# Hand-off from layer norm to the next matmul input: last four feature tiles moved to Pool with the conv buffer as staging, tile 1's modulation moved to DVE, block list and semaphore counts adjusted

A Trainium2 kernel in raw Bass, reviewed for correctness before it was run.

## The reference

~~~python
import jax, jax.numpy as jnp
from jax import lax
import numpy as np
D_MODEL = 2048
BATCH = 1
SEQ = 256
DEPTH = 2
N_MIXERS = 2
N_HEADS = 16
HEAD_DIM = D_MODEL // N_HEADS
D_FF = 4 * D_MODEL
CONV_WIDTH = 3
Q_BLOCK = 128
N_ATTN_LAYERS = (DEPTH + 1) // 2
N_CONV_LAYERS = DEPTH // 2
N_MOD = 6
DEEPNORM_ALPHA = (2.0 * DEPTH) ** 0.25
DEEPNORM_BETA = (8.0 * DEPTH) ** -0.25
LN_EPS = 1e-5
MOD_INIT_SCALE = 0.1
kernel_name = "hybrid_stickbreak_shortconv_deepnorm_adaln"
def layer_norm(x, g, b):
    xf = x.astype(jnp.float32)
    mu = jnp.mean(xf, axis=-1, keepdims=True)
    xc = xf - mu
    var = jnp.mean(xc * xc, axis=-1, keepdims=True)
    y = xc * lax.rsqrt(var + LN_EPS)
    return (y * g.astype(jnp.float32) + b.astype(jnp.float32)).astype(x.dtype)
def stick_breaking_attention(h, w_qkv, w_o):
    bsz, seq, _ = h.shape
    qkv = h @ w_qkv
    q, k, v = jnp.split(qkv, 3, axis=-1)
    q = q.reshape(bsz, seq, N_HEADS, HEAD_DIM)
    k = k.reshape(bsz, seq, N_HEADS, HEAD_DIM)
    v = v.reshape(bsz, seq, N_HEADS, HEAD_DIM)
    scale = HEAD_DIM ** -0.5
    outs = []
    for blk in range(seq // Q_BLOCK):
        start = blk * Q_BLOCK
        end = start + Q_BLOCK
        qb = q[:, start:end].astype(jnp.float32)
        kb = k[:, :end].astype(jnp.float32)
        vb = v[:, :end].astype(jnp.float32)
        z = jnp.einsum('bqhd,bkhd->bhqk', qb, kb) * scale
        t_idx = start + jnp.arange(Q_BLOCK)[:, None]
        s_idx = jnp.arange(end)[None, :]
        causal = s_idx < t_idx
        log_beta = jax.nn.log_sigmoid(z)
        log_1m = jnp.where(causal, jax.nn.log_sigmoid(-z), 0.0)
        log_stick = lax.cumsum(log_1m, axis=3, reverse=True) - log_1m
        a = jnp.where(causal, jnp.exp(log_beta + log_stick), 0.0)
        outs.append(jnp.einsum('bhqk,bkhd->bqhd', a, vb))
    o = jnp.concatenate(outs, axis=1).reshape(bsz, seq, D_MODEL).astype(h.dtype)
    return o @ w_o
def short_conv_mixer(h, w_in, conv_w, conv_b, w_out):
    bcu = h @ w_in
    b_gate, c_gate, u = jnp.split(bcu, 3, axis=-1)
    gated = c_gate * u
    y = lax.conv_general_dilated(
        gated, conv_w[:, None, :].astype(gated.dtype),
        window_strides=(1,), padding=[(CONV_WIDTH - 1, 0)],
        dimension_numbers=('NWC', 'WIO', 'NWC'),
        feature_group_count=D_MODEL) + conv_b
    return (b_gate * y) @ w_out
def sq_relu_mlp(h, w1, b1, w2, b2):
    return jnp.square(jax.nn.relu(h @ w1 + b1)) @ w2 + b2
def setup_inputs(seed: int = 0) -> dict:
    key = jax.random.key(seed)
    ks = jax.random.split(key, 20)
    d, f = D_MODEL, D_FF
    nrm = jax.random.normal
    x = nrm(ks[0], (BATCH, SEQ, d), jnp.float32)
    c = nrm(ks[1], (BATCH, d), jnp.float32)
    mod_w = nrm(ks[2], (DEPTH, d, N_MOD * d), jnp.float32) * (d ** -0.5) * MOD_INIT_SCALE
    mod_b = nrm(ks[3], (DEPTH, N_MOD * d), jnp.float32) * 0.01
    ln_g = 1.0 + 0.02 * nrm(ks[4], (DEPTH, 2, d), jnp.float32)
    ln_b = 0.02 * nrm(ks[5], (DEPTH, 2, d), jnp.float32)
    v_col_scale = jnp.concatenate([jnp.ones((2 * d,), jnp.float32),
                                   jnp.full((d,), DEEPNORM_BETA, jnp.float32)])
    attn_w_qkv = nrm(ks[6], (N_ATTN_LAYERS, d, 3 * d), jnp.float32) * (d ** -0.5) * v_col_scale
    attn_w_o = nrm(ks[7], (N_ATTN_LAYERS, d, d), jnp.float32) * (d ** -0.5) * DEEPNORM_BETA
    conv_w_in = nrm(ks[8], (N_CONV_LAYERS, d, 3 * d), jnp.float32) * (d ** -0.5)
    conv_w = nrm(ks[9], (N_CONV_LAYERS, CONV_WIDTH, d), jnp.float32) * (CONV_WIDTH ** -0.5)
    conv_b = nrm(ks[10], (N_CONV_LAYERS, d), jnp.float32) * 0.01
    conv_w_out = nrm(ks[11], (N_CONV_LAYERS, d, d), jnp.float32) * (d ** -0.5) * DEEPNORM_BETA
    mlp_w1 = nrm(ks[12], (DEPTH, d, f), jnp.float32) * (d ** -0.5) * DEEPNORM_BETA
    mlp_b1 = nrm(ks[13], (DEPTH, f), jnp.float32) * 0.01
    mlp_w2 = nrm(ks[14], (DEPTH, f, d), jnp.float32) * (f ** -0.5) * DEEPNORM_BETA
    mlp_b2 = nrm(ks[15], (DEPTH, d), jnp.float32) * 0.01
    return {"x": x, "c": c, "mod_w": mod_w, "mod_b": mod_b, "ln_g": ln_g, "ln_b": ln_b,
            "attn_w_qkv": attn_w_qkv, "attn_w_o": attn_w_o,
            "conv_w_in": conv_w_in, "conv_w": conv_w, "conv_b": conv_b, "conv_w_out": conv_w_out,
            "mlp_w1": mlp_w1, "mlp_b1": mlp_b1, "mlp_w2": mlp_w2, "mlp_b2": mlp_b2}
def reference(x, c, mod_w, mod_b, ln_g, ln_b, attn_w_qkv, attn_w_o,
              conv_w_in, conv_w, conv_b, conv_w_out, mlp_w1, mlp_b1, mlp_w2, mlp_b2):
    cond = jax.nn.silu(c)
    for i in range(DEPTH):
        mod = (cond @ mod_w[i] + mod_b[i])[:, None, :]
        sh_m, sc_m, g_m, sh_f, sc_f, g_f = jnp.split(mod, N_MOD, axis=-1)
        h = x * (1.0 + sc_m) + sh_m
        if i % N_MIXERS == 0:
            j = i // N_MIXERS
            y = stick_breaking_attention(h, attn_w_qkv[j], attn_w_o[j])
        else:
            j = i // N_MIXERS
            y = short_conv_mixer(h, conv_w_in[j], conv_w[j], conv_b[j], conv_w_out[j])
        x = layer_norm(DEEPNORM_ALPHA * x + (1.0 + g_m) * y, ln_g[i, 0], ln_b[i, 0])
        h = x * (1.0 + sc_f) + sh_f
        y = sq_relu_mlp(h, mlp_w1[i], mlp_b1[i], mlp_w2[i], mlp_b2[i])
        x = layer_norm(DEEPNORM_ALPHA * x + (1.0 + g_f) * y, ln_g[i, 1], ln_b[i, 1])
    return x
_drawn_inputs = setup_inputs
def setup_inputs(seed=0):
    import zlib
    import numpy as np
    out = dict(_drawn_inputs(seed))
    spreads = {}
    factors = {'mod_b': 5.646, 'conv_b': 8.0, 'mlp_b1': 8.0, 'mlp_b2': 5.372}
    for name, (base, spread) in spreads.items():
        noise = np.random.default_rng([zlib.crc32(name.encode()), seed]).standard_normal(out[name].shape)
        drawn = base * np.exp(spread * noise) if base else spread * noise
        out[name] = __import__('jax').numpy.asarray(drawn.astype(out[name].dtype))
    for name, factor in factors.items():
        out[name] = (out[name] * factor).astype(out[name].dtype)
    return out
~~~

## The kernel before

This version passed the check below.

Parts that the change does not touch are left out, as marked.

~~~python
from contextlib import ExitStack
import numpy as np
import concourse.bass as bass
from concourse import mybir
F32 = mybir.dt.float32
F32R = mybir.dt.float32r
ALU = mybir.AluOpType
ACT = mybir.ActivationFunctionType
ds = bass.ds
P = 128
CREDIT_RAW = 8
CREDIT_SPLIT = 4
CREDIT_BANKS = 2
CREDIT_STAGE = 2
SHIFT_M, SCALE_M, GATE_M, SHIFT_F, SCALE_F, GATE_F = range(6)
def build_trunk(nc, x, c, mod_w, mod_b, ln_g, ln_b, attn_w_qkv, attn_w_o,
                conv_w_in, conv_w, conv_b, conv_w_out, mlp_w1, mlp_b1, mlp_w2, mlp_b2, out):
    _, T, D = x.shape
    DEPTH = mod_w.shape[0]
    FF = mlp_w1.shape[2]
    KT = D // P
    TT = T // P
    HEADS = KT
    GC = 512
    GT = GC // P
    NCH = 8
    CK = KT // NCH
    NG = D // GC
    FC = FF // D
    SLOTS = 4
    ALPHA = (2.0 * DEPTH) ** 0.25
    EPS = 1e-5
    ZSCALE = float(P) ** -0.5
    assert DEPTH == 2 and T == 2 * P and KT == 16 and conv_w.shape[1] == 3
    W_QK = 0
    W_V = W_QK + 2 * NG
    W_O = W_V + NG
    W_MLP = [W_O + NG, 0]
    W_CIN = W_MLP[0] + 2 * NG * FC
    W_COUT = W_CIN + 3 * NG
    W_MLP[1] = W_COUT + NG
    W_END = W_MLP[1] + 2 * NG * FC
    S_CONV = 2 * NG * FC - NG
    S_MLP = [0, S_CONV + 2 * NG]
    OPEN = 2
    QUARTERS = KT // GT
    QM = 2 * NCH
    QW = OPEN * NCH // QUARTERS
    QC = QM + QW
    PRE = QUARTERS * QC // NCH - OPEN
    MC0 = QUARTERS * QM
    MD0 = 2 * QUARTERS
    M_ATTN = 0
    M_MLP = [4 * NG, 0]
    M_CONV = M_MLP[0] + 2 * NG * FC
    M_MLP[1] = M_CONV + 4 * NG
    MODT = 6 * KT
    STRIP_ATTN = 3 * KT // (4 * NG)
    STRIP_W1 = KT // (NG * FC)
    STRIP_W2 = 3 * KT // (NG * FC)
    STRIP_CONV = 2 * KT // (4 * NG)
    STRIP_MAX = max(STRIP_ATTN, STRIP_W1, STRIP_W2, STRIP_CONV) * P
    SUBS = 4
    SK = KT // SUBS
    V_C, V_MODB, V_LNG = 0, KT, KT + DEPTH * MODT
    V_LNB = V_LNG + 2 * DEPTH * KT
    V_CW = V_LNB + 2 * DEPTH * KT
    V_CB = V_CW + 3 * KT
    V_B2 = V_CB + KT
    V_B1 = V_B2 + DEPTH * KT
    V_ALL = V_B1 + DEPTH * FF // P
    ctx = ExitStack()
    with ctx:
        def sb(name, shape, dt=F32):
            return ctx.enter_context(nc.sbuf_tensor(name, shape, dt))
        def sem(name):
            return ctx.enter_context(nc.semaphore(name))
        with ExitStack() as early:
            q_t = early.enter_context(nc.sbuf_tensor("q_t", [P, KT, T], F32))
            k_t = early.enter_context(nc.sbuf_tensor("k_t", [P, KT, T], F32))
            v_tok = early.enter_context(nc.sbuf_tensor("v_tok", [P, TT, D], F32))
# ... lines 82 to 95 left out
        ZC = T + P
# ... lines 97 to 119 left out
        bank = [ctx.enter_context(nc.psum_tensor(f"bank{i}", [P, 512], F32)) for i in range(8)]
# ... lines 121 to 124 left out
        LEAD = 3
        STEPS = HEADS + 3
        M_HEADS = 3 * NG - OPEN
# ... lines 128 to 134 left out
        chunk_mult = sem("chunk_mult")
        banks_free = sem("banks_free")
        post_done = sem("post_done")
        hidden_high = sem("hidden_high")
        squared = sem("squared")
        mod_chain = sem("mod_chain")
        mod_sums = sem("mod_sums")
        mod_done = sem("mod_done")
        turned = sem("turned")
        turned_out = sem("turned_out")
        cond_act = sem("cond_act")
        cond_dve = sem("cond_dve")
        coefs = sem("coefs")
        h_act = sem("h_act")
        h_pool = sem("h_pool")
        h_high_done = sem("h_high_done")
        h_done = sem("h_done")
        att_z, att_act, att_l = sem("att_z"), sem("att_act"), sem("att_l")
        att_sp, att_spm, att_cum = sem("att_sp"), sem("att_spm"), sem("att_cum")
        att_a, att_am, att_o = sem("att_a"), sem("att_am"), sem("att_o")
        att_hi, att_lo = sem("att_hi"), sem("att_lo")
        conv_step = sem("conv_step")
        conv_c = sem("conv_c")
        mod_comb = sem("mod_comb")
        ln_t = sem("ln_t")
        ln_base = sem("ln_base")
        ln_gated = sem("ln_gated")
        ln_s = sem("ln_s")
        ln_piv = sem("ln_piv")
        ln_u = sem("ln_u")
        ln_ub = sem("ln_ub")
# ... lines 166 to 174 left out
        res_done = sem("res_done")
        y_init = sem("y_init")
        out_t = sem("out_t")
        out_c = sem("out_c")
        out_v = sem("out_v")
        out_dma = sem("out_dma")
        qkv_rows = attn_w_qkv[0].rearrange("(k p) n -> p k n", p=P)
        wo_rows = attn_w_o[0].rearrange("(k p) n -> p k n", p=P)
        cin_rows = conv_w_in[0].rearrange("(k p) n -> p k n", p=P)
        cout_rows = conv_w_out[0].rearrange("(k p) n -> p k n", p=P)
        w1_rows = [mlp_w1[i].rearrange("(k p) n -> p k n", p=P) for i in range(DEPTH)]
        w2_rows = [mlp_w2[i].rearrange("(k p) n -> p k n", p=P) for i in range(DEPTH)]
        mod_rows = [mod_w[i].rearrange("(k p) n -> p k n", p=P) for i in range(DEPTH)]
        def stage_tiles(m0, m1):
            return stage[:, (m0 // GT) % 2, m0 % GT:m0 % GT + m1 - m0, :]
        block = ctx.enter_context(nc.Block())
        @block.sync
        def _(sp_):
            mod_units = mod_rows[0].rearrange("p k (u n) -> p k u n", n=D)
            for r in range(QUARTERS):
                for n in range(QC):
                    at = r * QC + n
                    slot = at % NCH
                    sp_.wait_ge(raw_used, at + 1)
                    if n < QM:
                        j, part = n // 2, 1 - n % 2
                        src = mod_units[:, CK * j:CK * (j + 1), part, r * GC:(r + 1) * GC]
                    else:
                        g, k = (n - QM) // 2, r * GT + CK * ((n - QM) % 2)
                        src = qkv_rows[:, k:k + CK, g * GC:(g + 1) * GC]
                    sp_.dma_start(raw[:, slot, :, :], src).then_inc(raw_in[slot], 16)
# ... lines 206 to 258 left out
        def _(pool):
# ... lines 260 to 264 left out
            pool.memset(zeros[:], 0.0).then_inc(consts, 1)
            pool.memset(gated[:, :, 0:2], 0.0).then_inc(consts, 1)
            pool.memset(pivot_of[:], 1.0 / (D - GC)).then_inc(consts, 1)
            pool.wait_ge(consts, 8)
# ... lines 269 to 284 left out
            def step(ins):
                n_coef[0] += 1
                ins.then_inc(coefs, 1)
                pool.wait_ge(coefs, n_coef[0])
            def gate_coefficient(n):
                layer, half = n // 2, n % 2
                gate = layer * MODT + (GATE_F if half else GATE_M) * KT
                step(pool.tensor_scalar(coef[:, n, GATE1], mod[:, gate:gate + KT], 1.0, 1.0, ALU.add, ALU.mult))
            def residual_sums(n):
                mlp = n % 2 == 1
                if mlp:
                    pool.wait_ge(res_done, n * KT)
                    pool.wait_ge(post_done, CREDIT_STAGE + S_MLP[n // 2] + 2 * NG * (FC - 1))
                    for m in range(KT):
                        pool.tensor_scalar(y[:, m, :], y[:, m, :], coef[:, n, GATE1, m:m + 1], 1.0,
                                           ALU.mult, ALU.mult).then_inc(ln_gated, 1)
                        pool.wait_ge(ln_gated, (n // 2) * KT + m + 1)
                        pool.tensor_tensor(y[:, m, :], y[:, m, :], res[:, m, :], ALU.add).then_inc(ln_base, 1)
                for g in range(NG - 1):
                    pool.wait_ge(ln_t, n * KT + GT * (g + 1))
# ... lines 305 to 311 left out
                                           ).then_inc(ln_s, 1)
                pool.wait_ge(ln_piv, 2 * n + 2)
                if mlp:
                    pool.wait_ge(ln_base, (n // 2 + 1) * KT)
                ts = slice(KT - GT, KT)
                pool.tensor_tensor(y[:, ts, :], (y if mlp else res)[:, ts, :],
                                   piv_t.unsqueeze(1).to_broadcast([P, GT, T]), ALU.subtract).then_inc(ln_ub, 1)
            def sum_squares(n):
                for k in range(3):
                    b, a = divmod(k + 1, 2)
                    pool.wait_ge(ln_sq, 7 * n + b + 1)
                    if k:
                        pool.wait_ge(ln_q, 5 * n + k)
                    pool.tensor_tensor(q_pair, q_pair if k else stage[:, 0, 0:2], stage[:, b, 2 * a:2 * a + 2],
                                       ALU.add).then_inc(ln_q, 1)
            def take_off(n):
                pool.wait_ge(ln_off, 3 * n + 3)
                pool.wait_ge(ln_sq, 7 * (n + 1))
                pool.wait_ge(ln_t, n * KT + KT)
                for m0 in (2 * GT, 3 * GT):
                    yt = y[:, m0:m0 + GT, :]
                    pool.tensor_tensor(yt, yt, off_t.unsqueeze(1).to_broadcast([P, GT, T]), ALU.subtract
                                       ).then_inc(ln_yp, 1)
            def coefficients(n):
                half = n % 2
                g = vec[:, V_LNG + n * KT:V_LNG + (n + 1) * KT]
                b = vec[:, V_LNB + n * KT:V_LNB + (n + 1) * KT]
                k = coef[:, n]
                nl = (n + 1) // 2
                sh = nl * MODT + (SHIFT_M if half else SHIFT_F) * KT
                sc = sh + KT
                step(pool.tensor_scalar(k[:, SC1], mod[:, sc:sc + KT], 1.0, 1.0, ALU.add, ALU.mult))
                step(pool.tensor_tensor(k[:, A_], k[:, SC1], g, ALU.mult))
                step(pool.tensor_tensor(k[:, B_], k[:, SC1], b, ALU.mult))
                step(pool.tensor_tensor(k[:, B_], k[:, B_], mod[:, sh:sh + KT], ALU.add))
                step(pool.tensor_scalar(k[:, RES_A], g, ALPHA, 0.0, ALU.mult, ALU.add))
                step(pool.tensor_scalar(k[:, RES_B], b, ALPHA, 0.0, ALU.mult, ALU.add))
            def residual(n):
                h0, last = (n + 1) * KT, KT - GT
                for m in range(KT):
                    if m == 9:
                        pool.wait_ge(h_done, h0 + last - GT)
                        for t in range(last, KT):
                            pool.wait_ge(ln_x, n * KT + t + 1)
                            pool.tensor_scalar(stage_tiles(t, t + 1)[:, 0, :], y[:, t, :], coef[:, n, A_, t:t + 1],
                                               coef[:, n, B_, t:t + 1], ALU.mult, ALU.add).then_inc(h_pool, 1)
                    pool.wait_ge(ln_x, n * KT + m + 1)
                    pool.tensor_scalar(res[:, m, :], y[:, m, :], coef[:, n, RES_A, m:m + 1],
                                       coef[:, n, RES_B, m:m + 1], ALU.mult, ALU.add).then_inc(res_done, 1)
                    if n % 2 == 0:
                        b2 = V_B2 + (n // 2) * KT + m
                        pool.wait_ge(h_act, (n + 1) * KT + m + 1)
                        pool.wait_ge(res_done, n * KT + m + 1)
                        pool.tensor_scalar(y[:, m, :], zeros[:], vec[:, b2:b2 + 1], 1.0, ALU.add, ALU.mult
                                           ).then_inc(y_init, 1)
            gate_need = [KT // STRIP_ATTN + 1, M_CONV - NG, M_CONV, M_MLP[1] + NG * FC]
            need = [M_MLP[0], M_CONV, M_MLP[1]]
            for n in range(2 * DEPTH):
                pool.wait_ge(mod_done, MD0 + gate_need[n])
                gate_coefficient(n)
                residual_sums(n)
                sum_squares(n)
                if n < 2 * DEPTH - 1:
                    pool.wait_ge(mod_done, MD0 + need[n])
                    coefficients(n)
                take_off(n)
                if n < 2 * DEPTH - 1:
                    residual(n)
        GATE_DONE = [7 * n + 1 for n in range(2 * DEPTH)]
        COEF_DONE = [7 * n + 7 for n in range(2 * DEPTH - 1)]
        BLOCKS = [(0, 1), (1, 2), (2, 4), (4, 6), (6, 8)] + [(GT * b, GT * (b + 1)) for b in range(2, NG)]
        @block.scalar
        def _(act):
            batches = [
                [c.rearrange("b (k p) -> (b k) p", p=P), mod_b[0].rearrange("(k p) -> k p", p=P)],
                [mod_b[1].rearrange("(k p) -> k p", p=P)],
                [ln_g.rearrange("i j (k p) -> (i j k) p", p=P), ln_b.rearrange("i j (k p) -> (i j k) p", p=P)],
                [conv_w.rearrange("i w (k p) -> (i w k) p", p=P), conv_b.rearrange("i (k p) -> (i k) p", p=P),
                 mlp_b2.rearrange("i (k p) -> (i k) p", p=P)],
                [mlp_b1.rearrange("i (k p) -> (i k) p", p=P)],
            ]
            for b, parts in enumerate(batches):
                row = 0
                for part in parts:
                    n = part.shape[0]
                    act.dma_start(vrow[row:row + n, b, :], part).then_inc(small_in, 16)
                    row += n
            act.dma_start(tok[:, :, :], x[0].rearrange("(t p) d -> p t d", p=P)).then_inc(x_in, 16)
            act.preload_act_table_set("natural_log_exp_and_others")
            act.nop().then_inc(banks_free, CREDIT_BANKS)
            act.wait_ge(turned, 5)
            act.activation(vec[:, 0:V_CW], bank[7][:, 0:V_CW], ACT.Copy).then_inc(turned_out, 1)
            act.activation(vec[:, V_CW:V_ALL], bank[6][:, 0:V_ALL - V_CW], ACT.Copy).then_inc(turned_out, 1)
            act.wait_ge(turned_out, 1)
            act.activation(cond[:, 0, :], vec[:, V_C:V_C + KT], ACT.Exp, scale=-1.0).then_inc(cond_act, 1)
            for b in range(TT * NG):
                t, g = b // NG, b % NG
                act.wait_ge(turned, 5 + b + 1)
                act.activation(res[:, GT * g:GT * (g + 1), t * P:(t + 1) * P],
                               bank[b % 4][:, :].rearrange("p (k t) -> p k t", k=GT), ACT.Copy,
                               scale=ALPHA).then_inc(turned_out, 1)
            def high(w, j):
                act.wait_ge(raw_in[j], (w + PRE) * 16 + 16)
                act.wait_ge(chunk_mult, w * NCH + (j + 1))
                act.activation(w_high[:, j % SLOTS], raw[:, j], ACT.Copy).then_inc(high_done, 1)
            def highs(w):
                for j in range(SLOTS, NCH):
                    high(w, j)
                for j in range(SLOTS):
                    high(w + 1, j)
                act.wait_ge(chunk_mult, w * NCH + (CREDIT_SPLIT + NCH))
            def make_h(n, after):
                act.wait_ge(coefs, COEF_DONE[n - 1])
                for m0, m1 in BLOCKS:
                    act.wait_ge(ln_x, (n - 1) * KT + m1)
                    if m0 >= 2 * GT:
                        act.wait_ge(h_done, n * KT + m1 - 2 * GT)
                    else:
                        act.wait_ge(ln_var, n)
                    for m in range(m0, min(m1, KT - GT)):
                        ins = act.activation(stage_tiles(m, m + 1)[:, 0, :], y[:, m, :], ACT.Identity,
                                             scale=coef[:, n - 1, A_, m:m + 1], bias=coef[:, n - 1, B_, m:m + 1])
                        ins.then_inc(h_act, 1)
                    if m1 == KT:
                        act.wait_ge(h_pool, n * GT)
                        act.nop().then_inc(h_act, GT)
                    act.wait_ge(h_act, n * KT + m1)
                    act.activation(h_high[:, m0:m1, :], stage_tiles(m0, m1), ACT.Copy).then_inc(h_high_done, m1 - m0)
                    if m0 in (2, 4):
                        high(after, 1 + m0 // 2)
            act.wait_ge(turned_out, 2 + TT * NG)
            with act.Fori(0, QUARTERS // 2) as i:
                for q in range(2):
                    for n in range(QW):
                        at = q * QC + QM + n
                        act.wait_ge(raw_in[at % NCH], i * (16 * 2 * QC // NCH) + 16 * (at // NCH + 1))
                        act.wait_ge(chunk_mult, i * (2 * QW) + (q * QW + n + 1))
                        act.activation(w_high[:, n % SLOTS], raw[:, at % NCH], ACT.Copy).then_inc(high_done, 1)
                    act.wait_ge(cond_dve, i * 2 + (q + 4))
                    for m in range(GT):
                        t = i * (2 * GT) + (q * GT + m)
                        act.activation(stage[:, q, m, :], res[:, ds(t, 1), :].rearrange("p k t -> p (k t)"),
                                       ACT.Identity, scale=coef0[:, ds(t, 1)], bias=mod[:, ds(t, 1)]
                                       ).then_inc(h_act, 1)
                    act.wait_ge(h_act, i * (2 * GT) + (q + 1) * GT)
                    act.activation(h_high[:, ds(i * (2 * GT) + q * GT, GT), :], stage[:, q], ACT.Copy
                                   ).then_inc(h_high_done, GT)
            for j in range(SLOTS):
                high(OPEN, j)
            act.wait_ge(chunk_mult, OPEN * NCH + CREDIT_SPLIT)
            def empty(w, par, dst, scale=1.0, inc=banks_free):
                act.activation(dst(0), bank[2 * par][:, :], ACT.Copy, scale=scale)
                act.activation(dst(1), bank[2 * par + 1][:, :], ACT.Copy, scale=scale).then_inc(banks_free, 1)
            def to_tiles(t, g):
                return lambda b: t[:, ds(g * GT + 2 * b, 2), :].rearrange("p k t -> p (k t)")
# ... lines 467 to 475 left out
            def soft_log(s):
# ... lines 477 to 481 left out
                act.wait_ge(att_act, 2 * s + 1)
                act.activation(e, e, ACT.Exp, scale=-1.0).then_inc(att_act, 1)
                act.wait_ge(att_act, 2 * s + 2)
                act.activation(e, e, ACT.Ln, bias=1.0).then_inc(att_l, 1)
            for g in range(NG):
                if g < NG - 1:
# ... lines 488 to 505 left out
            def tail(n, w0):
                for g in range(NG):
                    if g < NG - 1:
                        highs(w0 + g)
                        act.wait_ge(ln_t, n * KT + GT * (g + 1))
                        act.nop().then_inc(banks_free, 1)
                        continue
                    for j in range(SLOTS, NCH):
                        high(w0 + g, j)
                    act.wait_ge(ln_piv, 2 * n + 1)
                    act.activation(piv_t, piv_ps[:, 0:T], ACT.Copy).then_inc(ln_piv, 1)
                    for b in range(NG - 1):
                        act.wait_ge(ln_u, (NG - 1) * n + b + 1)
# ... lines 519 to 525 left out
                    for m in range(KT - GT, KT):
                        act.wait_ge(ln_t, n * KT + m + 1)
                        act.activation(stage[:, 1, m % GT, :], y[:, m, :], ACT.Square).then_inc(ln_sq, 1)
                    act.nop().then_inc(banks_free, 1)
                act.wait_ge(ln_off, 3 * n + 1)
                act.activation(off2_t, off_ps[:, 0:T], ACT.Square).then_inc(ln_off, 1)
                act.activation(off_t, off_ps[:, 0:T], ACT.Copy).then_inc(ln_off, 1)
                if n < 2 * DEPTH - 1:
                    high(w0 + NG, 1)
                act.wait_ge(ln_rs, 4 * n + 1)
                act.activation(root_t, var_t, ACT.Ln).then_inc(ln_root, 1)
                act.wait_ge(ln_root, 2 * n + 1)
                act.activation(root_t, root_t, ACT.Exp, scale=-0.5).then_inc(ln_root, 1)
                if n < 2 * DEPTH - 1:
                    make_h(n + 1, w0 + NG)
            def hidden_group(layer, f, g, par):
# ... lines 542 to 551 left out
                act.wait_ge(squared, f * NG + g + (layer * NG * FC + 1))
                act.activation(hid_high[:, ds(g * GT, GT), :], stage[:, par], ACT.Copy).then_inc(hidden_high, 1)
            def down_group(layer, f, g, par):
                w = f * (2 * NG) + g + (W_MLP[layer] + NG)
# ... lines 556 to 589 left out
            for b in range(NG):
# ... lines 591 to 594 left out
                for m in range(GT * b, GT * (b + 1)):
                    act.wait_ge(ln_x, n * KT + m + 1)
                    act.activation(stage[:, b % 2, m % GT, :], y[:, m, :], ACT.Identity,
                                   scale=vec[:, V_LNG + n * KT + m:V_LNG + n * KT + m + 1],
                                   bias=vec[:, V_LNB + n * KT + m:V_LNB + n * KT + m + 1]
                                   ).then_inc(h_act, 1)
                if b:
                    rows_out(b - 1)
            rows_out(NG - 1)
        @block.vector
        def _(dve):
            dve.nop().then_inc(raw_used, CREDIT_RAW)
            dve.nop().then_inc(post_done, CREDIT_STAGE)
            dve.wait_ge(cond_act, 1)
            dve.tensor_scalar(cond[:, 0, :], cond[:, 0, :], 1.0, None, ALU.add).then_inc(cond_dve, 1)
            dve.wait_ge(cond_dve, 1)
            dve.reciprocal(cond[:, 0, :], cond[:, 0, :]).then_inc(cond_dve, 1)
            dve.wait_ge(cond_dve, 2)
            dve.wait_ge(turned_out, 2)
            dve.tensor_tensor(cond[:, 1, :], cond[:, 0, :], vec[:, V_C:V_C + KT], ALU.mult).then_inc(cond_dve, 1)
            dve.wait_ge(cond_dve, 3)
            def add_rows(m, k, rows, cols, part=0):
                acc = mod_acc[:, k % 2, part, 0:cols]
                if k < 2:
                    dve.tensor_scalar(acc, rows, cond[:, 1, k:k + 1], None, ALU.mult).then_inc(mod_chain, 1)
                else:
                    dve.wait_ge(mod_chain, m * KT + (MC0 + k - 1))
                    dve.scalar_tensor_tensor(out=acc, in0=rows, scalar=cond[:, 1, k:k + 1], in1=acc,
                                             op0=ALU.mult, op1=ALU.add).then_inc(mod_chain, 1)
            def add_sub(m, r, tiles):
                dve.wait_ge(mod_in[r], m * 16 + 16)
                for k in range(SK):
                    add_rows(m, SK * r + k, mod_raw[:, r, k, 0:tiles * P], tiles * P)
            def combine(m, tiles, part=0):
                dve.wait_ge(mod_chain, m * KT + (MC0 + KT))
                dve.tensor_tensor(mod_acc[:, 0, part, 0:tiles * P], mod_acc[:, 0, part, 0:tiles * P],
                                  mod_acc[:, 1, part, 0:tiles * P], ALU.add).then_inc(mod_comb, 1)
            def write_mod(m, tile, tiles):
                dve.wait_ge(mod_sums, m + (QUARTERS + 1))
                dve.tensor_tensor(mod[:, ds(tile, tiles)], mod_ps[:, 0:tiles], vec[:, ds(tile + V_MODB, tiles)],
                                  ALU.add).then_inc(mod_done, 1)
            with dve.Fori(0, QUARTERS // 2) as i:
                for q in range(2):
# ... lines 638 to 657 left out
                    dve.wait_ge(raw_used, i * (2 * QC) + (CREDIT_RAW + q * QC + QM))
                    dve.tensor_tensor(mod_acc[:, 0], mod_acc[:, 0], mod_acc[:, 1], ALU.add).then_inc(mod_comb, 1)
                    for n in range(QW):
                        at = q * QC + QM + n
                        dve.wait_ge(high_done, i * (2 * QW) + (q * QW + n + 1))
                        dve.tensor_tensor(w_low[:, n % SLOTS], raw[:, at % NCH], w_high[:, n % SLOTS].bitcast(F32),
                                          ALU.subtract).then_inc(raw_used, 1)
                    dve.wait_ge(mod_sums, r + 1)
                    for part, unit in ((0, SCALE_M), (1, SHIFT_M)):
# ... lines 667 to 670 left out
                    dve.tensor_scalar(coef0[:, ds(r * GT, GT)], mod[:, ds(r * GT + SCALE_M * KT, GT)], 1.0,
                                      1.0 / ALPHA, ALU.add, ALU.mult).then_inc(cond_dve, 1)
                    dve.wait_ge(h_high_done, i * (2 * GT) + (q + 1) * GT)
                    hs = ds(i * (2 * GT) + q * GT, GT)
                    dve.tensor_tensor(h_low[:, hs, :], stage[:, q], h_high[:, hs, :].bitcast(F32), ALU.subtract
                                      ).then_inc(h_done, GT)
            def low(w, j):
                dve.wait_ge(high_done, w * NCH + (j + 1))
                dve.tensor_tensor(w_low[:, j % SLOTS], raw[:, j], w_high[:, j % SLOTS].bitcast(F32),
                                  ALU.subtract).then_inc(raw_used, 1)
            def lows(w, strip=None, between=None):
                for j in range(SLOTS, NCH):
                    low(w, j)
                    if strip:
                        add_sub(strip[0], j - SLOTS, strip[1])
                if between:
                    between()
                for j in range(SLOTS):
                    low(w + 1, j)
                    if strip and j == 0:
                        combine(*strip)
            def low_h(n, m0, m1):
                dve.wait_ge(h_high_done, n * KT + m1)
                dve.tensor_tensor(h_low[:, m0:m1, :], stage_tiles(m0, m1), h_high[:, m0:m1, :].bitcast(F32),
                                  ALU.subtract).then_inc(h_done, m1 - m0)
            for j in range(SLOTS):
                low(OPEN, j)
            with dve.Fori(0, 3 * NG - OPEN - 1) as g:
                lows(g + (W_QK + OPEN), (g + M_ATTN, STRIP_ATTN))
                write_mod(g + M_ATTN, g * STRIP_ATTN + GATE_M * KT, STRIP_ATTN)
            def softplus(s):
                dve.wait_ge(att_l, s + 1)
                if s >= 3:
                    dve.wait_ge(att_cum, s - 2)
                dve.scalar_tensor_tensor(out=sp[s % 3], in0=z_ps[s % 3][:, 0:ZC], scalar=0.0,
                                         in1=soft[s % 2], op0=ALU.max, op1=ALU.add).then_inc(att_sp, 1)
            lows(W_O - 1, (M_HEADS - 1, STRIP_ATTN), lambda: [softplus(s) for s in range(LEAD)])
            write_mod(M_HEADS - 1, (M_HEADS - 1) * STRIP_ATTN + GATE_M * KT, STRIP_ATTN)
            for s in range(LEAD, STEPS):
                if s < HEADS:
                    softplus(s)
                o = s - 3
                dve.wait_ge(att_o, o + 1)
                dve.tensor_copy(h_high[:, o, :], o_ps[o % 2]).then_inc(att_hi, 1)
                m, k0 = divmod(2 * (s - LEAD), KT)
                dve.wait_ge(mod_in[k0 // SK], (M_HEADS + m) * 16 + 16)
# ... lines 717 to 719 left out
                dve.tensor_tensor(h_low[:, o, :], o_ps[o % 2], h_high[:, o, :].bitcast(F32),
                                  ALU.subtract).then_inc(att_lo, 1)
                if k0 + 2 == KT:
                    combine(M_HEADS + m, STRIP_ATTN, m)
                if s == STEPS // 2 + 5:
                    write_mod(M_HEADS, M_HEADS * STRIP_ATTN + GATE_M * KT, STRIP_ATTN)
            def layer_norm(n, after):
                def take_off(m0, m1):
                    yt = y[:, m0:m1, :]
                    dve.tensor_tensor(yt, yt, off_t.unsqueeze(1).to_broadcast([P, m1 - m0, T]), ALU.subtract
# ... lines 730 to 734 left out
                dve.scalar_tensor_tensor(out=var_t, in0=var_ps[:, 0:T], scalar=EPS, in1=off2_t, op0=ALU.add,
                                         op1=ALU.subtract).then_inc(ln_rs, 1)
                take_off(4, 8)
                dve.wait_ge(ln_root, 2 * n + 2)
                dve.tensor_tensor(new_t, root_t, root_t, ALU.mult).then_inc(ln_rs, 1)
                dve.wait_ge(ln_rs, 4 * n + 2)
                dve.scalar_tensor_tensor(out=new_t, in0=new_t, scalar=-0.5, in1=var_t, op0=ALU.mult,
                                         op1=ALU.mult).then_inc(ln_rs, 1)
                dve.wait_ge(ln_rs, 4 * n + 3)
                dve.scalar_tensor_tensor(out=root_t, in0=new_t, scalar=1.5, in1=root_t, op0=ALU.add,
                                         op1=ALU.mult).then_inc(ln_rs, 1)
                dve.wait_ge(ln_rs, 4 * n + 4)
                def normalise(m0, m1):
                    if m0 < 2 * GT:
                        dve.wait_ge(ln_y, 2 * n + m0 // GT + 1)
                    else:
                        dve.wait_ge(ln_yp, 2 * n + m0 // GT - 1)
                    yt = y[:, m0:m1, :]
                    dve.tensor_tensor(yt, yt, root_t.unsqueeze(1).to_broadcast([P, m1 - m0, T]), ALU.mult
                                      ).then_inc(ln_x, m1 - m0)
                for b in range(len(BLOCKS) + 1):
                    if b < len(BLOCKS):
                        normalise(*BLOCKS[b])
                    if after and b:
                        for behind in {1: (0, 1), 2: ()}.get(b, (b - 1,)):
                            low_h(n + 1, *BLOCKS[behind])
                            if behind in (2, 3, 4):
                                low(after, behind - 1)
            def tail(n, w0, strips):
                mlp = n % 2 == 1
                base = y if mlp else res
                dve.wait_ge(coefs, GATE_DONE[n])
                if n:
                    dve.wait_ge(res_done, n * KT)
                if mlp:
                    dve.wait_ge(post_done, CREDIT_STAGE + S_MLP[n // 2] + 2 * NG * FC - NG)
                piv = piv_t.unsqueeze(1).to_broadcast([P, GT, T])
                for g in range(NG):
                    last = g == NG - 1
                    def pivot():
                        dve.wait_ge(ln_piv, 2 * n + 2)
                        for b in range(NG - 1):
                            ts = slice(GT * b, GT * (b + 1))
                            dve.tensor_tensor(y[:, ts, :], y[:, ts, :], piv, ALU.subtract).then_inc(ln_u, 1)
                    def strip_of_heads():
                        write_mod(M_HEADS + 1, (M_HEADS + 1) * STRIP_ATTN + GATE_M * KT, STRIP_ATTN)
# ... lines 781 to 805 left out
                for a in range(2):
                    dve.wait_ge(ln_q, 5 * n + 3 + a)
                    dve.wait_ge(ln_sq, 7 * n + NG - 1)
                    dve.tensor_tensor(q_pair, q_pair, stage[:, 0, 2 * a:2 * a + 2], ALU.add).then_inc(ln_q, 1)
                if after:
                    low(after, 0)
                layer_norm(n, after)
            tail(0, W_O, (M_ATTN + 3 * NG, STRIP_ATTN, GATE_M * KT + 3 * NG * STRIP_ATTN))
            def hidden_group(layer, f, g, par):
# ... lines 815 to 817 left out
                dve.tensor_tensor(hid_low[:, ds(g * GT, GT), :], stage[:, par],
                                  hid_high[:, ds(g * GT, GT), :].bitcast(F32), ALU.subtract).then_inc(post_done, 1)
                write_mod(m, f * NG + g + (layer * MODT + GATE_F * KT), STRIP_W1)
            def down_group(layer, f, g, par):
# ... lines 822 to 826 left out
                yt = y[:, ds(g * GT, GT), :]
                dve.tensor_tensor(yt, yt, stage[:, par], ALU.add).then_inc(post_done, 1)
                if layer == 0:
                    write_mod(m, (f * NG + g) * STRIP_W2 + MODT, STRIP_W2)
# ... lines 831 to 848 left out
            with dve.Fori(0, NG // 2) as i:
                for par in range(2):
# ... lines 851 to 858 left out
                    for tap in (2, 1, 0):
                        for m in range(GT):
# ... lines 861 to 864 left out
                            if tap == 2:
                                dve.tensor_scalar(yt, src, cw, vec[:, ds(g * GT + (V_CB + m), 1)], ALU.mult,
                                                  ALU.add).then_inc(conv_step, 1)
                            else:
                                ins = dve.scalar_tensor_tensor(out=yt, in0=src, scalar=cw, in1=yt, op0=ALU.mult,
# ... lines 870 to 875 left out
            with dve.Fori(0, NG // 2) as i:
                for par in range(2):
# ... lines 878 to 882 left out
                    st, hg = stage[:, par], hid_high[:, ds(g * GT, GT), :]
                    dve.tensor_tensor(st, st, y[:, ds(g * GT, GT), :], ALU.mult).then_inc(conv_c, 1)
                    dve.wait_ge(conv_c, g * 2 + 1)
                    dve.tensor_copy(hg, st).then_inc(conv_c, 1)
# ... lines 887 to 897 left out
        def _(pe):
            pe.nop().then_inc(chunk_mult, CREDIT_SPLIT)
            pe.wait_ge(consts, 9)
            pe.wait_ge(small_in, 16 * 9)
# ... lines 902 to 938 left out
            for r in range(QUARTERS):
# ... lines 940 to 944 left out
                for n in range(QW):
                    g, jj = n // 2, n % 2
                    pe.wait_ge(h_done, GT * r + CK * (jj + 1))
                    pe.wait_ge(raw_used, CREDIT_RAW + QC * r + QM + n + 1)
                    for kk in range(CK):
# ... lines 950 to 964 left out
            def h_ready(n):
                return lambda j: pe.wait_ge(h_done, n * KT + CK * (j + 1))
            with pe.Fori(0, NG - OPEN // 2) as i:
                for par in range(2):
# ... lines 969 to 1043 left out
            def mlp(layer):
# ... lines 1045 to 1051 left out
                def hidden_ready(f):
                    return lambda j: pe.wait_ge(post_done, f * (2 * NG) + (CREDIT_STAGE + s0 + CK * j // GT + 1))
                with pe.Fori(0, FC - 1) as f:
                    up(f)
# ... lines 1056 to 1073 left out
            for b in range(NG):
                pe.wait_ge(h_act, 2 * DEPTH * KT + GT * (b + 1))
                for t in range(TT):
                    if b >= 2:
# ... lines 1078 to 1082 left out
_INS = ["x", "c", "mod_w", "mod_b", "ln_g", "ln_b", "attn_w_qkv", "attn_w_o", "conv_w_in", "conv_w",
        "conv_b", "conv_w_out", "mlp_w1", "mlp_b1", "mlp_w2", "mlp_b2"]
def kernel(**inputs):
# ... lines 1086 to 1089 left out
    for name in _INS:
        a = np.ascontiguousarray(inputs[name])
        arrays[f"in_{name}"] = a
        args.append(nc.dram_tensor(f"in_{name}", a.shape, mybir.dt.from_np(a.dtype), kind="ExternalInput").ap())
    shape = inputs["x"].shape
    out = nc.dram_tensor("out", shape, F32, kind="ExternalOutput").ap()
# ... lines 1096 to 1099 left out
~~~

## The change

The change shortens the path from a layer norm to the next matmul input by spreading work over idle engines. Pool now multiplies tiles 12 to 15 by the inverse root itself and writes their modulated form into the otherwise idle `gated` buffer, so those tiles no longer wait for a half of `stage`. DVE produces the modulated tile 1 while ScalarE produces tile 0. The last block (8, 12) counts for eight tiles, so consumers still see sixteen per norm.

~~~diff
--- before.py
+++ after.py
@@ -146,8 +146,9 @@
         cond_dve = sem("cond_dve")
         coefs = sem("coefs")
         h_act = sem("h_act")
         h_pool = sem("h_pool")
+        h_last = sem("h_last")
         h_high_done = sem("h_high_done")
         h_done = sem("h_done")
         att_z, att_act, att_l = sem("att_z"), sem("att_act"), sem("att_l")
         att_sp, att_spm, att_cum = sem("att_sp"), sem("att_spm"), sem("att_cum")
@@ -186,8 +187,9 @@
         w2_rows = [mlp_w2[i].rearrange("(k p) n -> p k n", p=P) for i in range(DEPTH)]
         mod_rows = [mod_w[i].rearrange("(k p) n -> p k n", p=P) for i in range(DEPTH)]
         def stage_tiles(m0, m1):
             return stage[:, (m0 // GT) % 2, m0 % GT:m0 % GT + m1 - m0, :]
+        h_gated = gated[:, :, 2:T + 2]
         block = ctx.enter_context(nc.Block())
         @block.sync
         def _(sp_):
             mod_units = mod_rows[0].rearrange("p k (u n) -> p k u n", n=D)
@@ -323,16 +325,19 @@
                     if k:
                         pool.wait_ge(ln_q, 5 * n + k)
                     pool.tensor_tensor(q_pair, q_pair if k else stage[:, 0, 0:2], stage[:, b, 2 * a:2 * a + 2],
                                        ALU.add).then_inc(ln_q, 1)
-            def take_off(n):
+            def last_tiles(n):
                 pool.wait_ge(ln_off, 3 * n + 3)
                 pool.wait_ge(ln_sq, 7 * (n + 1))
                 pool.wait_ge(ln_t, n * KT + KT)
                 for m0 in (2 * GT, 3 * GT):
                     yt = y[:, m0:m0 + GT, :]
                     pool.tensor_tensor(yt, yt, off_t.unsqueeze(1).to_broadcast([P, GT, T]), ALU.subtract
                                        ).then_inc(ln_yp, 1)
+                pool.wait_ge(ln_rs, 4 * n + 4)
+                pool.wait_ge(ln_yp, 3 * n + 2)
+                pool.tensor_tensor(yt, yt, root_t.unsqueeze(1).to_broadcast([P, GT, T]), ALU.mult).then_inc(ln_yp, 1)
             def coefficients(n):
                 half = n % 2
                 g = vec[:, V_LNG + n * KT:V_LNG + (n + 1) * KT]
                 b = vec[:, V_LNB + n * KT:V_LNB + (n + 1) * KT]
@@ -346,16 +351,13 @@
                 step(pool.tensor_tensor(k[:, B_], k[:, B_], mod[:, sh:sh + KT], ALU.add))
                 step(pool.tensor_scalar(k[:, RES_A], g, ALPHA, 0.0, ALU.mult, ALU.add))
                 step(pool.tensor_scalar(k[:, RES_B], b, ALPHA, 0.0, ALU.mult, ALU.add))
             def residual(n):
-                h0, last = (n + 1) * KT, KT - GT
+                pool.wait_ge(ln_yp, 3 * n + 3)
+                for m in range(KT - GT, KT):
+                    pool.tensor_scalar(h_gated[:, m % GT, :], y[:, m, :], coef[:, n, A_, m:m + 1],
+                                       coef[:, n, B_, m:m + 1], ALU.mult, ALU.add).then_inc(h_pool, 1)
                 for m in range(KT):
-                    if m == 9:
-                        pool.wait_ge(h_done, h0 + last - GT)
-                        for t in range(last, KT):
-                            pool.wait_ge(ln_x, n * KT + t + 1)
-                            pool.tensor_scalar(stage_tiles(t, t + 1)[:, 0, :], y[:, t, :], coef[:, n, A_, t:t + 1],
-                                               coef[:, n, B_, t:t + 1], ALU.mult, ALU.add).then_inc(h_pool, 1)
                     pool.wait_ge(ln_x, n * KT + m + 1)
                     pool.tensor_scalar(res[:, m, :], y[:, m, :], coef[:, n, RES_A, m:m + 1],
                                        coef[:, n, RES_B, m:m + 1], ALU.mult, ALU.add).then_inc(res_done, 1)
                     if n % 2 == 0:
@@ -373,14 +375,16 @@
                 sum_squares(n)
                 if n < 2 * DEPTH - 1:
                     pool.wait_ge(mod_done, MD0 + need[n])
                     coefficients(n)
-                take_off(n)
+                last_tiles(n)
                 if n < 2 * DEPTH - 1:
                     residual(n)
         GATE_DONE = [7 * n + 1 for n in range(2 * DEPTH)]
         COEF_DONE = [7 * n + 7 for n in range(2 * DEPTH - 1)]
-        BLOCKS = [(0, 1), (1, 2), (2, 4), (4, 6), (6, 8)] + [(GT * b, GT * (b + 1)) for b in range(2, NG)]
+        BLOCKS = [(0, 1), (1, 2), (2, 4), (4, 6), (6, 8), (8, 12)]
+        def counted(m0, m1):
+            return m1 - m0 + (GT if m1 == KT - GT else 0)
         @block.scalar
         def _(act):
             batches = [
                 [c.rearrange("b (k p) -> (b k) p", p=P), mod_b[0].rearrange("(k p) -> k p", p=P)],
@@ -423,21 +427,22 @@
             def make_h(n, after):
                 act.wait_ge(coefs, COEF_DONE[n - 1])
                 for m0, m1 in BLOCKS:
                     act.wait_ge(ln_x, (n - 1) * KT + m1)
-                    if m0 >= 2 * GT:
+                    if m0 == 2 * GT:
+                        act.wait_ge(h_pool, n * GT)
+                        act.activation(h_high[:, KT - GT:KT, :], h_gated, ACT.Copy).then_inc(h_last, 1)
                         act.wait_ge(h_done, n * KT + m1 - 2 * GT)
                     else:
                         act.wait_ge(ln_var, n)
-                    for m in range(m0, min(m1, KT - GT)):
-                        ins = act.activation(stage_tiles(m, m + 1)[:, 0, :], y[:, m, :], ACT.Identity,
-                                             scale=coef[:, n - 1, A_, m:m + 1], bias=coef[:, n - 1, B_, m:m + 1])
-                        ins.then_inc(h_act, 1)
-                    if m1 == KT:
-                        act.wait_ge(h_pool, n * GT)
-                        act.nop().then_inc(h_act, GT)
-                    act.wait_ge(h_act, n * KT + m1)
-                    act.activation(h_high[:, m0:m1, :], stage_tiles(m0, m1), ACT.Copy).then_inc(h_high_done, m1 - m0)
+                    for m in range(m0, m1):
+                        if m != 1:
+                            act.activation(stage_tiles(m, m + 1)[:, 0, :], y[:, m, :], ACT.Identity,
+                                           scale=coef[:, n - 1, A_, m:m + 1], bias=coef[:, n - 1, B_, m:m + 1]
+                                           ).then_inc(h_act, 1 + GT if m == KT - GT - 1 else 1)
+                    act.wait_ge(h_act, n * KT + (KT if m0 == 2 * GT else max(m1, 2)))
+                    act.activation(h_high[:, m0:m1, :], stage_tiles(m0, m1), ACT.Copy
+                                   ).then_inc(h_high_done, counted(m0, m1))
                     if m0 in (2, 4):
                         high(after, 1 + m0 // 2)
             act.wait_ge(turned_out, 2 + TT * NG)
             with act.Fori(0, QUARTERS // 2) as i:
@@ -689,11 +694,11 @@
                     low(w + 1, j)
                     if strip and j == 0:
                         combine(*strip)
             def low_h(n, m0, m1):
-                dve.wait_ge(h_high_done, n * KT + m1)
+                dve.wait_ge(h_high_done, n * KT + m0 + counted(m0, m1))
                 dve.tensor_tensor(h_low[:, m0:m1, :], stage_tiles(m0, m1), h_high[:, m0:m1, :].bitcast(F32),
-                                  ALU.subtract).then_inc(h_done, m1 - m0)
+                                  ALU.subtract).then_inc(h_done, counted(m0, m1))
             for j in range(SLOTS):
                 low(OPEN, j)
             with dve.Fori(0, 3 * NG - OPEN - 1) as g:
                 lows(g + (W_QK + OPEN), (g + M_ATTN, STRIP_ATTN))
@@ -747,15 +752,24 @@
                 def normalise(m0, m1):
                     if m0 < 2 * GT:
                         dve.wait_ge(ln_y, 2 * n + m0 // GT + 1)
                     else:
-                        dve.wait_ge(ln_yp, 2 * n + m0 // GT - 1)
+                        dve.wait_ge(ln_yp, 3 * n + 3)
                     yt = y[:, m0:m1, :]
                     dve.tensor_tensor(yt, yt, root_t.unsqueeze(1).to_broadcast([P, m1 - m0, T]), ALU.mult
-                                      ).then_inc(ln_x, m1 - m0)
+                                      ).then_inc(ln_x, counted(m0, m1))
                 for b in range(len(BLOCKS) + 1):
                     if b < len(BLOCKS):
                         normalise(*BLOCKS[b])
+                    if after and b == 1:
+                        dve.wait_ge(coefs, COEF_DONE[n])
+                        dve.wait_ge(ln_x, n * KT + 2)
+                        dve.tensor_scalar(stage_tiles(1, 2)[:, 0, :], y[:, 1, :], coef[:, n, A_, 1:2],
+                                          coef[:, n, B_, 1:2], ALU.mult, ALU.add).then_inc(h_act, 1)
+                    if after and b == len(BLOCKS):
+                        dve.wait_ge(h_last, n + 1)
+                        dve.tensor_tensor(h_low[:, KT - GT:KT, :], h_gated, h_high[:, KT - GT:KT, :].bitcast(F32),
+                                          ALU.subtract)
                     if after and b:
                         for behind in {1: (0, 1), 2: ()}.get(b, (b - 1,)):
                             low_h(n + 1, *BLOCKS[behind])
                             if behind in (2, 3, 4):
~~~

## The check

The check is the build for the chip, then a run in the instruction-level simulator with its race detector on. The run must end, and the outputs must be finite and agree with the reference within bounds. The ways it can end:

A. it passes
B. a data race: two accesses to the same memory (SBUF, PSUM or DRAM) that nothing orders, a PSUM bank conflict among them
C. a semaphore race: a wait that different increments can meet, or an increment or clear that is not ordered with a wait and can change what the wait sees
D. deadlock or hang: instructions wait on each other for ever, whether the build finds the cycle, the simulator stops, or the run times out
E. NaN or inf turns up in an output or on the way
F. wrong values: finite, but they differ from the reference by more than the check allows
G. a read of memory that was never written or still holds another tile's data, or an access out of bounds
H. the build refuses the kernel: no space, an operand or instruction that the hardware rules do not allow, or a check of the builder such as low-precision accumulation
I. the chip stops the program with an error

## The review, before the run

Values used: KT=16, GT=4, norms n=0..3, and make_h(1..3).

**Counts**
- `ln_x`: the blocks give 1+1+2+2+2+8 = 16. The 8 is safe because `normalise(8,12)` first waits for `ln_yp` at 3n+3, which includes Pool's multiply of tiles 12–15.
- `ln_yp`: two subtractions and one multiply make 3 per norm. Pool waits for 3n+2 before the multiply and 3n+3 before reading the result.
- `h_high_done` and `h_done`: each is 1+1+2+2+2+8 = 16. `low_h(8,12)` waits for n·16+8+8.
- `h_act`: tile 0 (ACT) 1, tile 1 (DVE) 1, tiles 2–7 six, tiles 8–10 three, tile 11 five, so 16. The final PE wait from 64 still fits.
- `h_pool` gains 4 per norm and `h_last` gains 1. `dve.wait_ge(h_last, n + 1)` matches make_h(n+1).

**Buffers**
- `h_gated`: Pool writes it, ACT reads after `h_pool`, and DVE reads after `h_last`. Conv reuse comes after those reads, and columns 0:2 stay zero. The allocation is not shown; a `[P, GT, T+2]` shape fits every visible use.
- `h_low[:, 12:16]` has no increment of its own. It precedes `low_h(8,12)` on the same in-order engine, whose `h_done` covers it. `empty` already uses this form.
- `stage[:, 0, 1]`: DVE writes it after consuming `var_ps`, so the squares are finished. ACT reuses that half only after `h_done` reaches n·16+4.
- `root_t`: Pool reads it after `ln_rs` 4n+4. The next ACT write follows DVE work that waited for Pool.

**Deadlock**
- ACT block (0,1) now waits for `max(m1, 2)`, so it needs DVE's tile 1. DVE issues that before its first `low_h`, so there is no cycle.
- DVE waits for `h_last` only after `normalise(8,12)`, which is what releases ACT. Pool's chain before `h_pool` needs only `ln_rs` and earlier items.

**Least trusted place: `h_act` now has two producers**
Previously only ACT raised it, so for tiles 0 to 11 value base+m+1 meant ACT had read `y[:, m]`. The Pool consumer is unchanged: for even n, `pool.wait_ge(h_act, (n + 1) * KT + m + 1)` guards the overwrite of `y[:, m, :]` with the b2 initial value.

Take n=0, m=0, where the wait is for 17.
- ACT's tile 0 raises 16 to 17 after `ln_x` ≥ 1, the coefficients and `ln_var`.
- DVE's tile 1 also raises `h_act` by 1, after `ln_x` ≥ 2 and the coefficients.
- Nothing orders these two. DVE waits for nothing from ACT's tile 0, and ACT waits for DVE only after issuing tile 0.

Either increment can therefore make 17. If DVE's comes first, Pool may overwrite `y[:, 0, :]` while ACT still reads it. Pool's other waits (`ln_yp`, `ln_x`, `res_done`) do not cover ACT's read.

The same holds for n=2 at value 49. ACT's own wait was raised to base+2, which needs both increments; Pool's wait at m=0 was not. From m=1 on there is no ambiguity: base+2 needs both, and ACT adds more only after its own base+2 wait.

In time the overwrite is probably late enough. Pool first does a 1024-element multiply and four modulations, while ACT's tile 0 takes well under a microsecond. Wrong numbers are therefore unlikely. A detector that asks which increments can satisfy a wait should object to the semaphore, or less likely to the accesses to `y[:, 0]`.

**Numerics and build**
The arithmetic is the same fp32 work on another engine. No Pool instruction touches PSUM. Access patterns and dtypes have precedents in the passing version.

Chances: A 0.19, B 0.10, C 0.62, D 0.03, E 0.01, F 0.02, G 0.01, H 0.02, I 0.00.
Forecast: C

## The result

The version failed with a semaphore race.

~~~text
SemaphoreRace: Pool (I-1642) waits for semaphore $130 h_act >= 17, which can be met by Activation (I-2904) (incremented it to 17) and also by DVE (I-6089) (incremented it to 18): on hardware the wait may pass after either.
~~~

## The repair

A later version passed the same check. Against the failing version:

~~~diff
--- before.py
+++ after.py
@@ -356,19 +356,19 @@
                 for m in range(KT - GT, KT):
                     pool.tensor_scalar(h_gated[:, m % GT, :], y[:, m, :], coef[:, n, A_, m:m + 1],
                                        coef[:, n, B_, m:m + 1], ALU.mult, ALU.add).then_inc(h_pool, 1)
                 for m in range(KT):
                     pool.wait_ge(ln_x, n * KT + m + 1)
                     pool.tensor_scalar(res[:, m, :], y[:, m, :], coef[:, n, RES_A, m:m + 1],
                                        coef[:, n, RES_B, m:m + 1], ALU.mult, ALU.add).then_inc(res_done, 1)
                     if n % 2 == 0:
                         b2 = V_B2 + (n // 2) * KT + m
-                        pool.wait_ge(h_act, (n + 1) * KT + m + 1)
+                        pool.wait_ge(h_act, (n + 1) * KT + max(m + 1, 2))
                         pool.wait_ge(res_done, n * KT + m + 1)
                         pool.tensor_scalar(y[:, m, :], zeros[:], vec[:, b2:b2 + 1], 1.0, ALU.add, ALU.mult
                                            ).then_inc(y_init, 1)
             gate_need = [KT // STRIP_ATTN + 1, M_CONV - NG, M_CONV, M_MLP[1] + NG * FC]
             need = [M_MLP[0], M_CONV, M_MLP[1]]
             for n in range(2 * DEPTH):
                 pool.wait_ge(mod_done, MD0 + gate_need[n])
                 gate_coefficient(n)
                 residual_sums(n)
~~~

## Why

The fault lies in a wait that the change left alone while it gave the semaphore a second producer. In the version before, every `h_act` increment in `make_h` came from ScalarE, which raised it in tile order. For tiles 0 to 11 a value of base + m + 1 therefore meant that ScalarE had finished reading `y[:, m, :]`; for tiles 12 to 15 ScalarE raised it only after its wait on `h_pool`, that is, after Pool's reads.

The change moved tile 1 to DVE. ScalarE now skips it with `if m != 1:`, and `layer_norm` on DVE writes `stage_tiles(1, 2)` and ends in `.then_inc(h_act, 1)`. The Pool consumer in `residual` still read `pool.wait_ge(h_act, (n + 1) * KT + m + 1)`.

For n=0 the base is 16. The opening loop has two trips of two quarters, and each quarter raises `h_act` by GT=4. At m=0 Pool waits for 16 + 1 = 17.

Two increments can follow 16:
- ScalarE's tile 0 needs `coefs`, `ln_x` at 1 and `ln_var` at 1.
- DVE's tile 1 needs `coefs` and `ln_x` at 2.

Neither waits for the other. DVE issues tile 1 without asking ScalarE for tile 0, and ScalarE waits for the sum of both only after it has issued tile 0.

In the simulated run ScalarE came first and made 17, and DVE then made 18. These are the two increments the message names. The other order is equally allowed, and in it 17 would mean only that tile 1 has been read.

That wait protects something real. Pool goes on to overwrite `y[:, m, :]` with `tensor_scalar(y[:, m, :], zeros[:], ...)`. At m=0 its other waits are on `ln_yp`, `ln_x` and `res_done`, and none of them depends on ScalarE's read of `y[:, 0, :]`.

The repair is one expression, `max(m + 1, 2)`. At m=0 Pool now waits for 18, which needs both increments in whichever order they come. No third increment can stand in for one of them. ScalarE's next one follows its own `act.wait_ge(h_act, n * KT + (KT if m0 == 2 * GT else max(m1, 2)))`, which in the first block also asks for base + 2.

The value is therefore a true statement that tiles 0 and 1 have both been read. This cures the missing order and does not merely quiet the check.

For m of 1 and above the expression gives the same number as before. Those waits were already sound, because from base + 2 on only ScalarE raises `h_act` within the norm.

The same line also covers n=2, where the wait at m=0 goes from 49 to 50. That trip has the same two producers, but the report names only 17, so whether it would have been reported separately is not run. Odd n skips this wait. Nothing else changed between the failing and the passing version, so the rest of the change, such as `h_gated`, `counted` and the `ln_yp` counts, played no part in this failure.

The evidence does not show whether the overwrite of `y[:, 0, :]` could ever overtake ScalarE's read in practice. The run reported the semaphore and no wrong value.

## On a chip

By the code it could do harm: if DVE's increment came first and ScalarE's tile 0 were late, Pool could write the b2 initial value over `y[:, 0, :]` while ScalarE still read it, and the next matmul input could be wrong. By estimate this is unlikely, since Pool first multiplies and modulates tiles 12 to 15 and computes `res[:, 0, :]`, but no wait excludes it. No chip run is shown.

## The review in hindsight

The review forecast C and named the cause, the wait and the value 17. The deciding step was to go beyond the totals. `h_act` still added up to 16 per norm, but the review asked who raises each unit, saw that ScalarE and DVE both do, and found a consumer, Pool's wait, that still relied on the old meaning.

It compared ScalarE's own wait, which the change had raised to base + 2, with Pool's wait at m=0, which had not been raised. It also limited the ambiguity to m=0 of even norms, and the repair, which changes only those waits, agrees. The two increments in the message are the two it listed. No real flaw shows.

## What to carry to other kernels

When a change lets a second engine raise an existing semaphore, list every wait on that semaphore, including those in functions the change does not edit. Correct totals prove nothing about intermediate values: a wait for base + 1 with two unordered producers says only that one of them has finished. One cure is to wait for the sum that needs both, and check that no later increment can fill in for one of them; another is to order the producers and check that the value waited for still includes every one the consumer depends on.
